# A change to a kernel

A Trainium2 kernel in Tile. Each change is traced through the code before it is run; then its result is given, and at the end why.

## The inputs

From the reference program:

~~~python
D_MODEL = 1024
BATCH = 1
SEQ = 1024
DEPTH = 2
DEC_BATCH = 1
DEC_SEQ = 32
PAST_LEN = 1024
CHUNK = 64
N_MIXERS = 2
N_SSM_LAYERS = (DEPTH + 1) // 2
N_ATTN_LAYERS = DEPTH // 2
SSM_GROUP = 16
SSM_GROUPS = D_MODEL // SSM_GROUP
SSM_STATE = 64
DT_MIN = 1e-3
DT_MAX = 1e-1
N_HEADS = 16
N_KV_HEADS = 4
HEAD_DIM = 64
ATTN_WIDTH = N_HEADS * HEAD_DIM
KV_WIDTH = N_KV_HEADS * HEAD_DIM
IDX_HEADS = 8
IDX_DIM = 64
TOPK_MAX = 256
Q_BLOCK = 128
ROT_DIM = HEAD_DIM // 4
ROPE_THETA = 500000.0
OFF_K = ATTN_WIDTH
OFF_V = OFF_K + KV_WIDTH
OFF_QI = OFF_V + KV_WIDTH
OFF_KI = OFF_QI + IDX_HEADS * IDX_DIM
OFF_WI = OFF_KI + IDX_DIM
IN_COLS = OFF_WI + IDX_HEADS
D_FF = 2816
CONV_W = 3
EPS = 1e-6
NEG = -1e30
kernel_name = "hybrid_s5_dsa_convffn_stream_step"
~~~

The reference program's inputs, by name, type and shape:

~~~text
x_prompt: float32 [1, 1024, 1024]
x_sample: float32 [1, 32, 1024]
state_ssm_re: float32 [1, 1, 64, 64]
state_ssm_im: float32 [1, 1, 64, 64]
cache_k: float32 [1, 1, 1024, 4, 64]
cache_v: float32 [1, 1, 1024, 4, 64]
cache_kidx: float32 [1, 1, 1024, 64]
cache_conv: float32 [2, 1, 2, 2816]
norm_mix: float32 [2, 1024]
norm_ffn: float32 [2, 1024]
ssm_lambda_re: float32 [1, 64, 64]
ssm_lambda_im: float32 [1, 64, 64]
ssm_log_dt: float32 [1, 64]
ssm_b_re: float32 [1, 64, 64, 16]
ssm_b_im: float32 [1, 64, 64, 16]
ssm_c_re: float32 [1, 64, 16, 64]
ssm_c_im: float32 [1, 64, 16, 64]
ssm_d: float32 [1, 1024]
ssm_w_glu: float32 [1, 1024, 2048]
ssm_b_glu: float32 [1, 2048]
attn_w_in: float32 [1, 1024, 2120]
attn_q_norm: float32 [1, 64]
attn_k_norm: float32 [1, 64]
attn_w_o: float32 [1, 1024, 1024]
ffn_w_up: float32 [2, 1024, 5632]
ffn_conv_w: float32 [2, 3, 2816]
ffn_conv_b: float32 [2, 2816]
ffn_w_down: float32 [2, 2816, 1024]
~~~

## The kernel

This version passes the check below. Parts that the changes do not touch are left out, as marked.

~~~python
import math
from contextlib import ExitStack, contextmanager
import numpy as np
import concourse.bass as bass
import concourse.tile as tile
from concourse import mybir
F32 = mybir.dt.float32
F32R = mybir.dt.float32r
I32 = mybir.dt.int32
AF = mybir.ActivationFunctionType
ALU = mybir.AluOpType
AX = mybir.AxisListType
PS = bass.MemoryType.PSUM
P = 128
D = 1024
KD = D // P
# ... lines 17 to 19 left out
BLK = 352
# ... lines 21 to 37 left out
MAGF = 12582912.0
# ... lines 39 to 44 left out
class Trunk:
    def __init__(self, tc, ctx, I, O):
        self.tc, self.nc, self.I, self.O = tc, tc.nc, I, O
        nc = self.nc
        self.const = ctx.enter_context(tc.tile_pool(name="const", bufs=1, reuse_waits="tile"))
        self.xp = ctx.enter_context(tc.tile_pool(name="xp", bufs=1, reuse_waits="tile"))
        self.ident = self.const.tile([P, P], F32, name="ident")
        nc.sync.dma_start(self.ident, I["c_ident"])
        self.ones = self.const.tile([P, 1], F32, name="ones")
        nc.vector.memset(self.ones, 1.0)
# ... lines 55 to 61 left out
        nc, I = self.nc, self.I
# ... lines 63 to 79 left out
    def ps(self, tag="mm"):
        return self.psp.tile([P, 512], F32, tag=tag, name="ps_" + tag, bufs={"mm": 6, "aux": 2, "s": 3, "t": 4, "o": 1}[tag])
    def open_psum(self, ctx):
        self.psp = ctx.enter_context(self.tc.tile_pool(name="psp", bufs=1, space=PS, reuse_waits="tile"))
    def load_vectors(self, pool):
        nc, I = self.nc, self.I
# ... lines 86 to 97 left out
        at = 0
# ... lines 99 to 107 left out
        for t in range(nt):
            n = min(P, total - t * P)
            ps = self.ps("aux")
            nc.tensor.transpose(ps[:, :n], rows[:n, t, :], self.ident[:n, :n])
# ... lines 112 to 115 left out
    def weight(self, view, pool=False):
# ... lines 117 to 122 left out
        if pool:
            nc.gpsimd.tensor_scalar(hi, raw, 1.0, 0.0, op0=ALU.mult, op1=ALU.add)
            nc.gpsimd.tensor_sub(lo, raw, hi.bitcast(F32))
        else:
            nc.scalar.copy(hi, raw)
            nc.vector.tensor_sub(lo, raw, hi.bitcast(F32))
        return hi, lo
    def product(self, ps, terms):
        nc = self.nc
        n = len(terms)
        for i, (wh, wl, xh, xl) in enumerate(terms):
# ... lines 134 to 136 left out
    def rsqrt(self, y, m, tmp, iters=3):
# ... lines 138 to 140 left out
        nc.vector.tensor_scalar(yi, yi, -1.0, float(MAGIC), op0=ALU.mult, op1=ALU.add)
        for _ in range(iters):
            nc.vector.tensor_mul(tmp, y, y)
            nc.vector.scalar_tensor_tensor(tmp, tmp, -0.5, m, op0=ALU.mult, op1=ALU.mult)
            nc.vector.scalar_tensor_tensor(y, tmp, 1.5, y, op0=ALU.add, op1=ALU.mult)
    def norm_block(self, b, gname, g0):
# ... lines 147 to 162 left out
        ps = self.ps("aux")
        for j, o in enumerate(range(0, BLK, P)):
            n = min(P, BLK - o)
            nc.tensor.matmul(ps[:n, j : j + 1], acc[:, o : o + n], self.ones, start=True, stop=True)
# ... lines 167 to 170 left out
        for j, o in enumerate(range(0, BLK, P)):
            n = min(P, BLK - o)
            nc.vector.tensor_scalar(ms[:n, j : j + 1], ps[:n, j : j + 1], 1.0 / D, EPS, op0=ALU.mult, op1=ALU.add)
        self.rsqrt(rs, ms, tm)
        pb = self.ps("aux")
        PX = (1, 3, 5)
        for j, o in enumerate(range(0, BLK, P)):
            n = min(P, BLK - o)
            nc.tensor.matmul(pb[:, o : o + n], rs[:n, j : j + 1].to_broadcast([n, P]), self.ident[:n, :n], start=True, stop=True)
        for k in range(KD):
            xn = self.sm.tile([P, BLK], F32, tag="nxn", name="nxn", bufs=self.nx)
            nc.vector.scalar_tensor_tensor(xn, self.xt[:, k, sl], self.col(gname, g0 + k), pb[:, :BLK], op0=ALU.mult, op1=ALU.mult)
            nc.scalar.copy(self.xh[k][:, sl], xn)
# ... lines 184 to 186 left out
    def load_x(self, raw, m):
        nc = self.nc
        for t0 in range(0, 9, 4):
            ps = self.ps("aux")
            n = min(4, 9 - t0) * P if t0 < 8 else TS
            for t in range(t0, min(t0 + 4, 9)):
                c = P if t < 8 else TS
                nc.tensor.transpose(ps[:, (t - t0) * P : (t - t0) * P + c], raw[:c, t], self.ident[:c, :c])
            nc.any.tensor_copy(self.xt[:, m, t0 * P : t0 * P + n], ps[:, :n])
    def store_block(self, pool, b):
# ... lines 197 to 200 left out
        for o, n in [(o, min(P, e - o)) for o in range(b * BLK, e, P)] + ([(TP, TS)] if b == NB - 1 else []):
            row = pool.tile([P, D], F32, tag="yrow", name="yrow", bufs=2)
            for h in range(2):
                ps = self.ps()
                for k in range(4):
                    nc.tensor.transpose(ps[:n, k * P : (k + 1) * P], self.xt[:, 4 * h + k, o : o + n], self.ident)
                nc.scalar.copy(row[:n, h * 512 : (h + 1) * 512], ps[:n, :])
            nc.sync.dma_start(yp[o : o + n] if o < TP else ys[:n], row[:n])
    def exp(self, pool, dst, x):
# ... lines 210 to 216 left out
        nc.vector.tensor_scalar(k, r, 1.0 / math.log(2.0), MAGF, op0=ALU.mult, op1=ALU.add)
        nc.vector.tensor_scalar_sub(k, k, MAGF)
        l2h = 0.693359375
        nc.vector.scalar_tensor_tensor(r, k, -l2h, r, op0=ALU.mult, op1=ALU.add)
        nc.vector.scalar_tensor_tensor(r, k, l2h - math.log(2.0), r, op0=ALU.mult, op1=ALU.add)
        nc.vector.tensor_scalar_mul(q, r, 1.0 / 5040.0)
        for c in (720.0, 120.0, 24.0, 6.0, 2.0, 1.0):
            nc.vector.scalar_tensor_tensor(q, q, 1.0 / c, r, op0=ALU.add, op1=ALU.mult)
        nc.vector.tensor_scalar_add(ki, k, 127.0)
        nc.vector.tensor_single_scalar(ki, ki, 23, op=ALU.logical_shift_left)
        nc.vector.scalar_tensor_tensor(dst, q, 1.0, ki.bitcast(F32), op0=ALU.add, op1=ALU.mult)
# ... lines 228 to 239 left out
    def ssm_loads(self, tmp):
        nc, I = self.nc, self.I
        G, N = 64, 64
        lam = tmp.tile([G, 2, N], F32, name="lam")
        ldt = tmp.tile([G, 1], F32, name="ldt")
# ... lines 245 to 247 left out
        hin = tmp.tile([G, 2, N], F32, name="hin")
        dsk = tmp.tile([G, 16], F32, name="dsk")
        gn = tmp.tile([G, 16], F32, name="gn")
        bb = tmp.tile([G, 3, N, 16], F32, name="bb")
        cc = tmp.tile([G, 16, 3, N], F32, name="cc")
# ... lines 253 to 259 left out
        for r, nm in enumerate(("re", "im", "re")):
# ... lines 261 to 268 left out
        for r, nm in enumerate(("re", "im", "re")):
            nc.sync.dma_start(cc[:, :, r], I["ssm_c_" + nm][0])
        return dict(lam=lam, ldt=ldt, hin=hin, dsk=dsk, gn=gn, bb=bb, cc=cc, x=x, xs=xs)
    def ssm_params(self, pool, tmp, ld):
        nc, I = self.nc, self.I
        G, N = 64, 64
        small = [G, N]
# ... lines 276 to 281 left out
        dt = tmp.tile([G, 1], F32, name="dt")
# ... lines 283 to 291 left out
        nc.vector.tensor_scalar(k, th, 1.0 / (2 * math.pi), MAGF, op0=ALU.mult, op1=ALU.add)
        nc.vector.tensor_scalar_sub(k, k, MAGF)
# ... lines 294 to 299 left out
        nc.vector.scalar_tensor_tensor(t1, k, -w1, th, op0=ALU.mult, op1=ALU.add)
        nc.vector.scalar_tensor_tensor(t1, k, -w2, t1, op0=ALU.mult, op1=ALU.add)
        nc.vector.scalar_tensor_tensor(r, k, -w3, t1, op0=ALU.mult, op1=ALU.add)
        nc.vector.tensor_sub(rl, t1, r)
        nc.vector.scalar_tensor_tensor(rl, k, -w3, rl, op0=ALU.mult, op1=ALU.add)
# ... lines 305 to 307 left out
        nc.vector.scalar_tensor_tensor(cs, r, -1.0, r, op0=ALU.mult, op1=ALU.max)
        nc.scalar.activation(sn, sn, AF.Sin)
        nc.scalar.activation(cs, cs, AF.Sin, scale=-1.0, bias=halfpi[:G])
        self.exp(tmp, mg, mg)
        pr = tmp.tile([G, 9, N], F32, name="pr")
        pi = tmp.tile([G, 9, N], F32, name="pi")
# ... lines 314 to 320 left out
        fr = tmp.tile([G, 1, N], F32, name="fr")
        fi = tmp.tile([G, 1, N], F32, name="fi")
# ... lines 323 to 331 left out
        nc.vector.tensor_mul(fi[:, 0], pi[:, 1], lre)
        nc.vector.tensor_mul(t2, nre, lim)
        nc.vector.tensor_sub(fi[:, 0], fi[:, 0], t2)
        nc.vector.tensor_mul(fi[:, 0], fi[:, 0], den)
        for n in (1, 2, 4):
            yr = pr[:, n : n + 1].to_broadcast([G, n, N])
            yi = pi[:, n : n + 1].to_broadcast([G, n, N])
            self.cmul(tmp, pr[:, n + 1 : 2 * n + 1], pi[:, n + 1 : 2 * n + 1], pr[:, 1 : n + 1], pi[:, 1 : n + 1], yr, yi)
        tr = tmp.tile([G, 34, 2, N], F32, tag="tr", name="tr")
        t = self.cmul(tmp, None, None, pr[:, 0:8], pi[:, 0:8], fr.to_broadcast([G, 8, N]), fi.to_broadcast([G, 8, N]))
        nc.vector.tensor_sub(tr[:, 0:8, 0], t[0], t[1])
        nc.scalar.copy(tr[:, 0:8, 1], tr[:, 0:8, 0])
        nc.vector.tensor_add(tr[:, 8:16, 1], t[2], t[3])
        nc.scalar.mul(tr[:, 8:16, 0], tr[:, 8:16, 1], -1.0)
        for h in range(2):
            nc.scalar.copy(tr[:, 16:24, h], pr[:, 1:9])
            nc.scalar.mul(tr[:, 24:32, h], pi[:, 1:9], -1.0)
        m8 = tmp.tile(small, F32, name="m8")
        nc.vector.tensor_mul(m8, mg, mg)
        nc.vector.tensor_mul(m8, m8, m8)
        for h in range(2):
            nc.vector.tensor_mul(tr[:, 32, h], m8, m8)
        nc.vector.tensor_copy(tr[:, 33], hin)
        smt = pool.tile([P, 34, G], F32, name="smt")
        slot = lambda s: 7 - s if s < 8 else (23 - s if s < 16 else s)
        for b0 in range(0, 34, 8):
            ps = self.ps()
            n = min(8, 34 - b0)
            for s in range(b0, b0 + n):
                o = slot(s) - b0
                nc.tensor.transpose(ps[:, o * G : (o + 1) * G], tr[:, s].rearrange("g h n -> g (h n)"), self.ident[:G, :G])
            nc.any.tensor_copy(smt[:, b0 : b0 + n], ps[:, : n * G].rearrange("p (s g) -> p s g", g=G))
        ka = float(np.round(4 / math.pi * 2**11) / 2**11)
        kb = 4 / math.pi - ka
        ra = tmp.tile(small, F32R, name="ra")
        rb = tmp.tile(small, F32, name="rb")
        pt = tmp.tile(small, F32, name="pt")
        st = tmp.tile(small, F32, name="st")
        t3 = tmp.tile(small, F32, name="t3")
        nc.vector.tensor_copy(ra, r)
        raf = ra.bitcast(F32)
        nc.vector.tensor_sub(rb, r, raf)
        nc.vector.tensor_scalar_mul(pt, raf, ka)
        nc.vector.tensor_scalar(t3, pt, MAGF, MAGF, op0=ALU.add, op1=ALU.subtract)
        nc.vector.tensor_sub(pt, pt, t3)
        nc.vector.tensor_scalar_mul(st, rl, 4 / math.pi)
        nc.vector.scalar_tensor_tensor(st, rb, 4 / math.pi, st, op0=ALU.mult, op1=ALU.add)
        nc.vector.scalar_tensor_tensor(st, raf, kb, st, op0=ALU.mult, op1=ALU.add)
        wo = tmp.tile([P, 3, 2, N], F32R, name="wo")
        wof = wo.bitcast(F32)
# ... lines 382 to 392 stand in the diff
        for r in range(3):
            nc.gpsimd.tensor_mul(bb[:, r], bb[:, r], gn.rearrange("g (n q) -> g n q", n=1).to_broadcast([G, N, 16]))
        bst, bsw, ca, cb = (pool.tile([P, G, 16], F32, name=n, tag=n) for n in ("bst", "bsw", "ca", "cb"))
        for dst, src, r0, perm, scale in (
            (bst, bb, 0, True, None), (bsw, bb, 1, True, None), (ca, cc, 0, False, sgn), (cb, cc, 1, False, None)):
            for h in range(2):
                ps = self.ps()
                for q in range(8):
                    if perm:
                        v = src.rearrange("g r n q -> g (r n) q")[:, r0 * N : (r0 + 2) * N, 8 * h + q]
                    else:
                        v = src.rearrange("g q r n -> g q (r n)")[:, 8 * h + q, r0 * N : (r0 + 2) * N]
                    nc.tensor.transpose(ps[:, q * G : (q + 1) * G], v, self.ident[:G, :G])
                o = dst[:, :, 8 * h : 8 * h + 8].rearrange("p g q -> p q g")
                i = ps.rearrange("p (q g) -> p q g", g=G)
                if scale is None:
                    nc.scalar.copy(o, i)
                else:
                    nc.scalar.mul(o, i, scale)
        dsg = tmp.tile([G, 16], F32, name="dsg")
        nc.vector.tensor_mul(dsg, dsk, gn)
        ps = self.ps()
        nc.tensor.transpose(ps[:16, :G], dsg, self.ident[:G, :G])
        dg = pool.tile([16, G], F32, name="dg")
        nc.vector.tensor_copy(dg, ps[:16, :G])
        flat = "g a b c -> g (a b c)"
        ld["free"] = bb.rearrange(flat), cc.rearrange(flat), tr.rearrange("g a b c -> g (a b c)")
        return dict(smt=smt, wo=wo, bst=bst, bsw=bsw, ca=ca, cb=cb, dg=dg)
    def _fill(self, pool, name, shape, v):
        t = pool.tile(shape, F32, name=name)
        self.nc.vector.memset(t, v)
        return t
    def ssm_input(self, tmp, ld, uT, wo):
        nc, I = self.nc, self.I
        x, xs = ld["x"], ld["xs"]
        ss = tmp.tile([P, KD, 8], F32, name="ss")
        ms = tmp.tile([P, 9], F32, name="msx")
        rs = tmp.tile([P, 9], F32, name="rsx")
        tm = tmp.tile([P, 9], F32, name="tmx")
        nc.vector.memset(ms[:, 8:9], 1.0)
        n = TS + 16
        junk = tmp.tile([P, 8, P], F32, tag="junk", name="junk", bufs=2)
        nc.scalar.activation(junk[:n].rearrange("p j f -> p (j f)"), xs, AF.Square, accum_out=ms[:n, 8:9])
        for o in range(KD):
            junk = tmp.tile([P, 8, P], F32, tag="junk", name="junk", bufs=2)
            nc.scalar.activation(junk, x[o], AF.Square)
            nc.vector.tensor_reduce(ss[:, o], junk, axis=AX.X, op=ALU.add)
        nc.vector.tensor_reduce(ms[:, 0:8], ss.rearrange("p o j -> p j o"), axis=AX.X, op=ALU.add)
        nc.vector.tensor_scalar(ms, ms, 1.0 / D, EPS, op0=ALU.mult, op1=ALU.add)
        self.rsqrt(rs, ms, tm)
        us = tmp.tile([n, D], F32, name="us")
        nc.vector.tensor_scalar_mul(us, xs, rs[:n, 8:9])
        u, um = [], []
        for o in range(KD):
            t = self.xp.tile([P, 8, 8, 16], F32, tag="xl", name="u", bufs=KD)
            (nc.gpsimd if o % 3 == 2 else nc.vector).tensor_mul(
                t.rearrange("p g j q -> p j g q"), x[o].rearrange("p j (g q) -> p j g q", q=16),
                rs[:, 0:8].rearrange("p (j a b) -> p j a b", a=1, b=1).to_broadcast([P, 8, 8, 16]))
            u.append(t)
        with self.tc.tile_pool(name="usd", bufs=1, space=bass.MemoryType.DRAM) as dp:
            usd = dp.tile([n, D], F32, name="usd")
            nc.sync.dma_start(usd, us)
            um = tmp.tile([96, 4, 8, 16], F32, name="um")
            v = usd.rearrange("(c j) (t g q) -> c t g j q", j=8, t=4, q=16)
            for c in range(6):
                for t in range(4):
                    nc.sync.dma_start(um[16 * c : 16 * c + 16, t], v[c, t])
        ps = self.ps("aux")
        for t in range(4):
            nc.tensor.transpose(ps[:, 96 * t : 96 * t + 96], um[:, t].rearrange("p j q -> p (j q)"), self.ident[:96, :96])
        nc.scalar.copy(uT, ps[:, :384].rearrange("p (t c g) -> p t c g", c=6, g=16))
        ws = []
        for o in range(KD):
            t = self.xp.tile([16, 3, P], F32R, tag="xh", name="wog", bufs=KD)
            for h in range(2):
                nc.gpsimd.dma_start(t[8 * h : 8 * h + 8], wo[64 * h + 8 * o : 64 * h + 8 * o + 8])
            ws.append(t)
        return u, ws
    def ssm(self):
        nc, I, O = self.nc, self.I, self.O
        C = 134
        with ExitStack() as ctx:
# ... lines 475 to 482 stand in the diff
                tz = [pool.tile([P, 8, P], F32, name=f"tz{i}") for i in range(2)]
                m8s = [pool.tile([P, 8, C], F32, name=f"m8{i}") for i in range(2)]
                sel = pool.tile([16, 3, 3 * C], F32R, name="sel")
                sraw = tmp.tile([16, 3, 3 * C], F32, name="sraw")
                nc.scalar.dma_start(sraw, I["c_sel"])
                nc.scalar.copy(sel, sraw)
                uT = pool.tile([P, 4, 6, 16], F32, name="uT")
                for t in tz:
                    nc.gpsimd.memset(t, 0.0)
                for t in m8s:
                    nc.gpsimd.memset(t[:, :, 0:6:5], 0.0)
                par = self.ssm_params(pool, tmp, ld)
                u, wo = self.ssm_input(tmp, ld, uT, par["wo"].rearrange("p v h n -> p v (h n)"))
            smt = par["smt"]
            mq = self._fill(pool, "mq", [P, 1], -0.25)
            sc2 = pool.tile([P, 1], F32, name="sc2")
            bi2 = pool.tile([P, 1], F32, name="bi2")
# ... lines 500 to 505 stand in the diff
            def taps(o):
                gs = slice(8 * o, 8 * o + 8)
                bc = lambda v: v.rearrange("p d (g q) -> p g d q", q=1).to_broadcast([P, 8, 8, 16])
                bg = lambda v: v.rearrange("p g (d q) -> p g d q", d=1).to_broadcast([P, 8, 8, 16])
                ix = wk.tile([P, 8, 8, 16], F32, tag="ix", name="ix", bufs=2)
                tt = wk.tile([P, 8, 8, 16], F32, tag="tt", name="tt", bufs=1)
                nc.gpsimd.tensor_mul(tt, bc(smt[:, 8:16, gs]), bg(par["bsw"][:, gs]))
                nc.vector.tensor_mul(ix, bc(smt[:, 0:8, gs]), bg(par["bst"][:, gs]))
                nc.vector.tensor_add(ix, ix, tt)
                cp = wk.tile([P, 8, 9, 16], F32, tag="cp", name="cp", bufs=2)
                tt = wk.tile([P, 8, 8, 16], F32, tag="tt", name="tt", bufs=1)
                nc.gpsimd.tensor_mul(tt, bc(smt[:, 24:32, gs]), bg(par["cb"][:, gs]))
                nc.scalar.copy(cp[:, :, 0, :], par["ca"][:, gs])
                nc.vector.tensor_mul(cp[:, :, 1:9, :], bc(smt[:, 16:24, gs]), bg(par["ca"][:, gs]))
                nc.vector.tensor_add(cp[:, :, 1:9, :], cp[:, :, 1:9, :], tt)
                cps = wk.tile([P, 8, 8, 16], F32, tag="cps", name="cps", bufs=2)
                nc.sync.dma_start(cps[0:64], cp[64:128, :, 1:9, :])
                nc.sync.dma_start(cps[64:128], cp[0:64, :, 1:9, :])
                m8 = m8s[o % 2]
                for a, b in ((1, 5), (6, C)):
                    nc.gpsimd.tensor_scalar(
                        m8[:, :, a:b], smt[:, 32, gs].rearrange("p (g c) -> p g c", c=1).to_broadcast([P, 8, b - a]), 1.0, 0.0, op0=ALU.mult, op1=ALU.add)
                return dict(ix=ix, cp=cp, cps=cps, m8=m8, tz=tz[o % 2], inm=[])
            def maps(o, d):
                ix, cp = d["ix"], d["cp"]
                gs = slice(8 * o, 8 * o + 8)
                kr = wk.tile([16, 8, P], F32, tag="kr", name="kr", bufs=1)
                dgi = wk.tile([16, 8, 16], F32, tag="dgi", name="dgi", bufs=1)
                nc.gpsimd.tensor_mul(
                    dgi, self.ident[:16, :16].rearrange("p (g q) -> p g q", g=1).to_broadcast([16, 8, 16]),
                    par["dg"][:, gs].rearrange("p (g q) -> p g q", q=1).to_broadcast([16, 8, 16]))
                for h in range(2):
                    ps = self.ps("aux")
                    for g in range(4):
                        nc.tensor.matmul(ps[:16, g * P : (g + 1) * P], ix[:, 4 * h + g, 7], cp[:, 4 * h + g, 0:8, :], start=True, stop=True)
                    nc.scalar.copy(kr[:, 4 * h : 4 * h + 4], ps[:16].rearrange("p (g s) -> p g s", s=P))
                nc.gpsimd.tensor_add(kr[:, :, 0:16], kr[:, :, 0:16], dgi)
                for j in range(8):
                    nc.sync.dma_start(d["tz"][16 * j : 16 * j + 16, :, 16 * j : P], kr[:, :, 0 : P - 16 * j])
                for h in range(2):
                    inm = wk.tile([P, 4, 192], F32, tag="inm", name="inm", bufs=3)
                    ps = self.ps("aux")
                    for g in range(4):
                        nc.tensor.transpose(ps[:, g * P : (g + 1) * P], ix[:, 4 * h + g].rearrange("p d q -> p (d q)"), self.ident)
                    v = ps.rearrange("p (g s) -> p g s", s=P)
                    nc.scalar.copy(inm[:, :, 0:P], v)
                    nc.scalar.copy(inm[:, :, P:192], v[:, :, 0:64])
                    d["inm"].append(inm)
            def angles(o, s):
                g0 = G0[s]
                ng = min(3, 8 - g0)
                W, W2 = ng * C, W3(ng)
# ... lines 558 to 570 stand in the diff
                nc.scalar.activation(cos, v3(pb), AF.Abs)
                nc.scalar.activation(sin, v3(pb), AF.Abs, bias=mq)
                nc.scalar.activation(cos, cos, AF.Sin, scale=-2 * math.pi, bias=self.halfpi)
                nc.scalar.activation(sin, sin, AF.Sin, scale=sc2, bias=bi2)
                pu = self.ps()
                for g in range(ng):
                    nc.tensor.transpose(pu[:, g * P : (g + 1) * P], u[o][:, g0 + g].rearrange("p j q -> p (j q)"), self.ident)
                ut = wk.tile([P, 3, C], F32, tag="ut", name="ut", bufs=3)[:, :ng]
                a = o % 2 * 8 + g0
                nc.gpsimd.tensor_copy(ut[:, :, 0:6], uT[:, o // 2, :, a : a + ng].rearrange("p c g -> p g c"))
                nc.scalar.copy(ut[:, :, 6:], pu[:, : ng * P].rearrange("p (g c) -> p g c", c=P))
                return dict(o=o, s=s, g0=g0, ng=ng, gg=gg, v3=v3, cs=cs, cos=cos, sin=sin, ut=ut)
            def states(d, w):
                g0, ng, ut, v3 = w["g0"], w["ng"], w["ut"], w["v3"]
                p1, p2 = self.ps(), self.ps()
                for g in range(ng):
                    inm = d["inm"][(g0 + g) // 4][:, (g0 + g) % 4]
                    nc.tensor.matmul(p1[:, g * C : (g + 1) * C], inm[:, 0:P], ut[:, g], start=True, stop=True)
                    nc.tensor.matmul(p2[:, g * C : (g + 1) * C], inm[:, 64:192], ut[:, g], start=True, stop=True)
                ga = wk.tile([P, 3, C], F32, tag="ga", name="ga", bufs=2)[:, :ng]
                gb = wk.tile([P, 3, C], F32, tag="gb", name="gb", bufs=1)[:, :ng]
                nc.scalar.copy(ga[:, :, 0], smt[:, 33, w["gg"]])
                gc = ga[:, :, 1:]
                nc.vector.tensor_mul(gc, v3(p1)[:, :, 1:], w["cos"][:, :, 1:])
                nc.vector.tensor_mul(gb[:, :, 1:], v3(p2)[:, :, 1:], w["sin"][:, :, 1:])
                nc.vector.tensor_add(gc, gc, gb[:, :, 1:])
                en = wk.tile([P, 3, C], F32, tag="en", name="en", bufs=2)[:, :ng]
                nc.vector.tensor_tensor_scan(flat(en), flat(d["m8"][:, g0 : g0 + ng]), flat(ga), 0.0, op0=ALU.mult, op1=ALU.add)
                pp = wk.tile([P, 2, 3, C + 1], F32, tag="pp", name="pp", bufs=2)[:, :, :ng]
                pc, pq = pp[:, 0], pp[:, 1]
                nc.gpsimd.memset(pp[:, :, :, 0:1], 0.0)
                nc.vector.tensor_mul(pp[:, :, :, 1:], en.rearrange("p (s g) c -> p s g c", s=1).to_broadcast([P, 2, ng, C]), w["cs"])
                nc.gpsimd.tensor_copy(fcs[:, :, :, w["gg"]].rearrange("p s f g -> p s g f"), pp[:, :, :, 5 : C + 1 : C - 5])
                w["pc"], w["pq"] = pc, pq
            yo = {}
            def outputs(d, w):
                o, g0, ng, ut = w["o"], w["g0"], w["ng"], w["ut"]
                if g0 == 0:
                    yo[o] = wk.tile([P, 8, C], F32, tag="yo", name="yo", bufs=2)
                py = self.ps()
                for g in range(ng):
                    oy = py[:, g * C : (g + 1) * C]
                    nc.tensor.matmul(oy, d["tz"][:, g0 + g], ut[:, g], start=True, stop=False)
                    nc.tensor.matmul(oy, d["cp"][:, g0 + g, 1:9, :].rearrange("p d q -> p (d q)"), w["pc"][:, g, 0:C], start=False, stop=False)
                    nc.tensor.matmul(oy, d["cps"][:, g0 + g].rearrange("p d q -> p (d q)"), w["pq"][:, g, 0:C], start=False, stop=True)
                nc.scalar.copy(yo[o][:, g0 : g0 + ng], w["v3"](py))
            def rows(o):
                last = o == KD - 1
                zo = wk.tile([P, 8, C], F32, tag="cp" if last else "zo", name="zo", bufs=2 if last else 1)
                for i in range(8):
# ... lines 621 to 624 left out
                x = wk.tile([P, T], F32, tag="zt", name="zt", bufs=1)
# ... lines 626 to 628 left out
                nc.scalar.copy(xh, x)
# ... lines 630 to 636 left out
            for i, (o, s) in enumerate(subs):
# ... lines 638 to 645 left out
                if o + 1 < KD:
                    if s == 0:
                        ops[o + 1] = taps(o + 1)
                        if o == KD - 2:
                            first = self.glu_first(pool, wk)
                    if s == 1:
                        maps(o + 1, ops[o + 1])
                    if (o, s) == (1, 2):
                        self.load_vectors(wk)
            outputs(ops[KD - 1], ws[len(subs) - 1])
            ps = self.ps("aux")
            nc.tensor.matmul(ps[:, :P], fcs[:, 0].rearrange("p f g -> p (f g)"), self.ident, start=True, stop=False)
            nc.tensor.matmul(ps[:, :P], fcs[:, 1].rearrange("p f g -> p (f g)"), swap, start=False, stop=True)
            fin = wk.tile([P, P], F32, tag="dgi", name="fin", bufs=1)
            nc.vector.tensor_copy(fin, ps[:, :P])
            for f, nm in enumerate(("sample", "prompt")):
                nc.gpsimd.dma_start(O["ssm_re_" + nm][0, 0], fin[64 * f : 64 * f + 64, 0:64])
                nc.gpsimd.dma_start(O["ssm_im_" + nm][0, 0], fin[64 * f : 64 * f + 64, 64:128])
            rows(KD - 1)
            first()
    def glu_weight(self, new, m, half, e=None):
        nc = self.nc
        w = self.I["ssm_w_glu"][0].rearrange("(k g q) f -> q g k f", g=8, q=16)
        c = half * D + m * P
        raw, hi, lo = (new(i) for i in range(3))
        for k in range(KD):
            (e or nc.sync).dma_start(raw[:, k], w[:, :, k, c : c + P])
        nc.scalar.copy(hi, raw)
        nc.vector.tensor_sub(lo, raw, hi.bitcast(F32))
        return hi, lo
    def glu_first(self, pool, wk):
        nc = self.nc
        rooms = (((wk, "tt", 1), (pool, "bst", 1), (pool, "bsw", 1)), ((wk, "ix", 2), (pool, "ca", 1), (pool, "cb", 1)))
        def new(half):
            def tile(i):
                p, tag, bufs = rooms[half][i]
                return p.tile([P, KD, P], F32R if i else F32, tag=tag, name=f"g{i}", bufs=bufs)
            return tile
        ws = [self.glu_weight(new(half), 0, half, nc.gpsimd if half else None) for half in range(2)]
        def products():
            self.first = [[self.ps()[:, :BLK] for _ in ws] for _ in range(NB)]
            for ks in (range(KD - 1), (KD - 1,)):
                for b in range(NB):
                    for ps, w in zip(self.first[b], ws):
                        self.glu_part(ps, w, b, ks)
        return products
    def glu_part(self, ps, w, b, ks):
        nc = self.nc
        hi, lo = w
        sl = slice(b * BLK, (b + 1) * BLK)
        for k in ks:
            xh, xl = self.xh[k][:, sl], self.xl[k][:, sl]
            nc.tensor.matmul(ps, hi[:, k], xh, start=(k == 0), stop=False)
            nc.tensor.matmul(ps, hi[:, k], xl, start=False, stop=False)
            nc.tensor.matmul(ps, lo[:, k], xh, start=False, stop=(k == KD - 1))
    def glu(self, after_block):
        nc, I = self.nc, self.I
        xp = I["x_prompt"][0].rearrange("(t p) f -> p t f", p=P)
        with self.tc.tile_pool(name="glu", bufs=2, reuse_waits="tile") as gp:
            def weight(m, half):
                def tile(i):
                    n = f"gw{m % 2}" if i else "graw"
                    return gp.tile([P, KD, P], F32R if i else F32, tag=n, name=n, bufs=4 if i else 2)
                return self.glu_weight(tile, m, half, nc.gpsimd if m == 1 and half else None)
            def residual(m):
                raw = gp.tile([P, 9, P], F32, tag="xcol", name="xcol")
                nc.sync.dma_start(raw[:, 0:8], xp[:, :, m * P : (m + 1) * P])
# ... lines 713 to 719 stand in the diff
                x = residual(m)
                if m == AHEAD:
                    self.behind.append(self.loaded)
                for b in range(NB):
                    sl = slice(b * BLK, (b + 1) * BLK)
                    if m:
                        pa, pg = sums = [self.ps()[:, :BLK] for _ in ws]
                        for ps, w in zip(sums, ws):
                            self.glu_part(ps, w, b, range(KD))
                    else:
                        pa, pg = self.first[b]
                    if b == 0:
                        self.load_x(x, m)
                    sg = gp.tile([P, BLK], F32, tag="sg", name="sg")
                    nc.scalar.activation(sg, pg, AF.Sigmoid, bias=self.col("b_glu", KD + m))
                    nc.vector.scalar_tensor_tensor(sg, pa, self.col("b_glu", m), sg, op0=ALU.add, op1=ALU.mult)
                    nc.vector.tensor_add(self.xt[:, m, sl], self.xt[:, m, sl], sg)
                    if m == KD - 1:
                        after_block(b)
    def project(self, ps, t, w, kw, a, b):
        o, n = self.toks[t]
        for k in range(KD):
            hi, lo = w[k // kw]
            c = k % kw
            xh, xl = self.xh[k][:, o : o + n], self.xl[k][:, o : o + n]
            self.nc.tensor.matmul(ps, xh, hi[:, c, a:b], start=(k == 0), stop=False)
            self.nc.tensor.matmul(ps, xh, lo[:, c, a:b], start=False, stop=False)
            self.nc.tensor.matmul(ps, xl, hi[:, c, a:b], start=False, stop=(k == KD - 1))
    def open_spares(self):
        rooms = (
            ("nacc0", ("cosk", 144), ("sink", 144), ("gaink", 64)),
            ("nacc1", ("wi", 72), ("ksh", 32), ("ksl", 32), ("rki", 32), ("ki0", 128)),
            ("nsq", ("cosq", 144), ("sinq", 144), ("gainq", 64)),
            ("nsq", ("ssk", 36), ("krs", 36), ("tmk", 36), ("wc0", 1), ("wc1", 1), ("ki1", 128)),
            ("nxn", ("rot", 192), ("fold", 128)),
            ("nxn", ("qs", 256)),
        )
        self.spares, self.turns = {}, {"ki": 0}
        for tag, *parts in rooms:
            t = self.sm.tile([P, BLK], F32, tag=tag, name="room", bufs={"nsq": self.nq, "nxn": self.nx}.get(tag, 1))
            o = 0
            for name, n in parts:
                self.spares[name] = t[:, o : o + n]
                for late, early in (("ssq", "fold"), ("tmq", "wi")):
                    if name == early:
                        self.spares[late] = t[:, o : o + 144]
                o += n
    def spare(self, name, shape):
        v = self.spares[name]
        if len(shape) == 2:
# ... lines 770 to 782 left out
    def split_rows(self, hi, lo, ps):
        nc = self.nc
        nc.scalar.copy(hi, ps)
        nc.vector.tensor_sub(lo, ps, hi.bitcast(F32))
    def stack(self, dst, ps):
        nc = self.nc
        nc.scalar.copy(dst, ps)
        nc.vector.tensor_sub(dst[64:128], ps[64:128], dst[64:128].bitcast(F32))
    def attn_inputs(self, ctx):
        nc, I = self.nc, self.I
# ... lines 793 to 800 left out
        W = I["attn_w_in"][0].rearrange("(k p) f -> p k f", p=P)
# ... lines 802 to 811 left out
        with ExitStack() as pctx:
# ... lines 813 to 816 left out
            for nm, src in (("q", "attn_q_norm"), ("k", "attn_k_norm")):
                g = self.spare("gain" + nm, [64])
                nc.sync.dma_start(g, I[f"attn_{nm}_norm"][0:1].to_broadcast([P, 64]))
                c, s = (self.spare(n + nm, [NT, 16]) for n in ("cos", "sin"))
                row = lambda a, b: g[:, a:b].rearrange("p (t c) -> p t c", t=1).to_broadcast([P, NT, b - a])
# ... lines 822 to 840 left out
    def index_scores(self, ip, W, OQI, OKI, cos, sin, sc):
        nc, I, O = self.nc, self.I, self.O
# ... lines 843 to 850 left out
        tab = lambda v, t, n, h: v[:n, t : t + 1].to_broadcast([n, h, 16])
        def keys(t, ps):
            o, n = self.toks[t]
            ki = self.spare(self.turn("ki"), [2, 64])
            nc.scalar.copy(ki[:n], ps[:n, 0:64].rearrange("p (d c) -> p d c", d=1).to_broadcast([n, 2, 64]))
            nc.scalar.mul(wi[:n, t], ps[:n, 64:72], 8.0**-0.5)
            self.rotary(nc.vector, rki[:n], ki[:n], tab(cos, t, n, 2), tab(sin, t, n, 2))
            nc.sync.dma_start((O["kidx_prompt"][0, 0, o : o + n] if t < 8 else O["kidx_sample"][0, 0]), ki[:n, 0])
            def rest():
                pt = self.ps("aux")
                nc.tensor.transpose(pt[:, :n], ki[:n].rearrange("p d c -> p (d c)"), self.ident[:n, :n])
# ... lines 862 to 866 left out
        def queries(t, ps, h0):
            n = self.toks[t][1]
            qi = ip.tile([P, 4, 2, 64], F32, tag="qi", name="qi", bufs=2)
            nc.scalar.copy(qi[:n], ps[:n, :256].rearrange("p (h d c) -> p h d c", d=1, c=64).to_broadcast([n, 4, 2, 64]))
            self.rotary(nc.vector, rqi[:n], qi[:n].rearrange("p h d c -> p (h d) c"), tab(cos, t, n, 8), tab(sin, t, n, 8))
            def rest():
                pt = self.ps("aux")
                for h in range(4):
                    nc.tensor.transpose(pt[:, h * n : (h + 1) * n], qi[:n, h].rearrange("p d c -> p (d c)"), self.ident[:n, :n])
# ... lines 876 to 888 left out
        def prompt_logits(t, q, h0, hs):
            for h in hs:
                for c0 in range(0, ext[t], 512):
# ... lines 892 to 897 left out
                    else:
                        nc.vector.scalar_tensor_tensor(s, r, g, s, op0=ALU.mult, op1=ALU.add)
        wk = [(0, 3), (3, 6), (6, 8)]
        wa = [self.weight(W[:, a:b, OQI + 256 : OKI + 72]) for a, b in wk]
# ... lines 902 to 916 left out
        sums = []
# ... lines 918 to 931 left out
        def sample_split(j, kr):
            pt = self.ps("aux")
            for i in range(2):
                nc.tensor.transpose(pt[:, i * P : (i + 1) * P], kr[:, i].rearrange("p d c -> p (d c)"), self.ident)
            k2 = ip.tile([P, 2, 264], F32R, tag="raw", name="k2", bufs=RB)
            self.split_rows(k2[:, 0, 0:256], k2[:, 1, 0:256], pt[:, 0:256])
            for i, own in enumerate((ksh, ksl)):
                nc.scalar.copy(k2[:, i, 256:264], own[:, 8 * j : 8 * j + 8])
            return k2
        def sample_sum(j, rs):
# ... lines 942 to 945 left out
            if j == 3:
                s8 = ip.tile([P, 264], F32, tag="r", name="s8", bufs=3)
                nc.scalar.copy(s8, sums[0][:, 0:264])
# ... lines 949 to 966 left out
        for i, (t, h0) in enumerate(todo):
# ... lines 968 to 990 left out
    def select(self, mp, wk, sc):
# ... lines 992 to 999 left out
        junk = [wk.tile([P, T], BF, tag="r", name="junk", bufs=3) for _ in range(3)]
# ... lines 1001 to 1003 left out
        for i, nm in enumerate(("cnt", "need", "thr", "key", "m", "cand", "up", "val", "x")):
# ... lines 1005 to 1007 left out
        for i, t in enumerate(ts):
            nc.vector.memset(d["thr"][:, i : i + 1], 2 * K - ext[t] if i < ns else K)
        def count(x):
            for i, t in enumerate(ts):
# ... lines 1012 to 1015 left out
                else:
                    turn[0] ^= 1
                    nc.vector.tensor_scalar(junk[turn[0]][: rows(t), : ext[t]], v, c, 0.0, op0=ALU.is_ge, op1=ALU.add, accum_out=o)
# ... lines 1019 to 1037 left out
        for i, t in enumerate(ts):
            self.found[t] = dict(sc=sc[t][: rows(t)], sign=i < ns, **{nm: cut(d[nm], i) for nm in ("val", "need", "key", "m", "up")})
    def make_mask(self, t, tile):
# ... lines 1041 to 1050 left out
        def above():
            nc.vector.tensor_scalar(gt, sc, v, 0.0, op0=ALU.is_gt, op1=ALU.add, accum_out=need)
        above()
        if d["sign"]:
            nc.vector.tensor_scalar(d["up"], need, 256.0, 1.0, op0=ALU.is_ge, op1=ALU.mult)
            nc.vector.tensor_tensor(d["key"], d["key"], d["up"], op=ALU.add)
            nc.vector.tensor_tensor(d["val"], d["key"], d["m"], op=ALU.bitwise_xor)
            above()
        nc.vector.tensor_scalar(eq, sc, v, 1.0, op0=ALU.is_equal, op1=ALU.mult)
        nc.vector.tensor_tensor_scan(c, eq, eq, 0.0, op0=ALU.add, op1=ALU.max)
        nc.vector.tensor_scalar(need, need, -1.0, 256.0, op0=ALU.mult, op1=ALU.add)
        nc.vector.scalar_tensor_tensor(eq, c, need, eq, op0=ALU.is_le, op1=ALU.mult)
        nc.gpsimd.tensor_add(eq, gt, eq)
        nc.gpsimd.tensor_scalar(self.mask[t][:n], eq, self.BIG, -self.BIG, op0=ALU.mult, op1=ALU.add)
# ... lines 1065 to 1067 left out
    def pool_split(self, hi, lo, x):
        nc = self.nc
        if HIA:
            nc.scalar.copy(hi, x)
        else:
            nc.gpsimd.tensor_scalar(hi, x, 1.0, 0.0, op0=ALU.mult, op1=ALU.add)
        nc.gpsimd.tensor_sub(lo, x, hi.bitcast(F32))
    def columns(self, wk, ws, a, beside):
        nc = self.nc
        raws = [wk.tile([P, 3, 4, 64], F32, tag="raw", name="raw", bufs=RB) for _ in ws]
        for t in range(a, a + 3):
            n = self.toks[t][1]
            for w, raw in zip(ws, raws):
# ... lines 1081 to 1085 left out
                beside(nc.scalar.copy(dst, ps[:n, :256]).ins)
# ... lines 1087 to 1094 left out
    def heads(self, wk, raw, a, tab, ss, pool=True):
# ... lines 1096 to 1098 left out
        sq = wk.tile([P, 12, 64], F32, tag="kl", name="sq")
# ... lines 1100 to 1108 left out
        if n > 1:
            nc.vector.tensor_reduce(ss[:, 4 * a : 4 * a + 12], sq[:, :, 0:n], axis=AX.X, op=ALU.add)
        else:
            nc.gpsimd.tensor_copy(ss[:, 4 * a : 4 * a + 12], sq[:, :, 0])
        nc.gpsimd.tensor_mul(r3[:, :, 16:64], r3[:, :, 16:64], gain[:, 16:64].rearrange("p (t c) -> p t c", t=1).to_broadcast([P, 12, 48]))
        bc = lambda v: v[:, a : a + 3].rearrange("p t (h c) -> p t h c", h=1).to_broadcast([P, 3, 4, 16])
        self.rotary(nc.gpsimd, self.spare("rot", [3, 4, 16]), raw, bc(cos), bc(sin))
        return r3
    def project_heads(self, wk, jobs, W, tabs, pool, beside=lambda ins: None):
        nc, O = self.nc, self.O
        at = {"k": 1024, "v": 1280}
# ... lines 1120 to 1126 left out
        for a in range(0, 9, 3):
            for j, raw, s in zip(jobs, self.columns(wk, ws, a, beside), ss):
                if j == "v":
                    self.rows_out(nc.scalar, raw, a, ((self.vd[0:TP], self.vd[TP:T]), (rows(O["v_prompt"]), rows(O["v_sample"]))))
                elif j == "k":
                    rs, tm = self.spare("krs", [36]), self.spare("tmk", [36])
                    r3 = self.heads(wk, raw, a, tabs["k"], s, False)
                    s, r = (v[:, 4 * a : 4 * a + 12] for v in (s, rs))
                    nc.vector.tensor_scalar(s, s, 1.0 / 64.0, EPS, op0=ALU.mult, op1=ALU.add)
                    self.rsqrt(r, s, tm[:, 4 * a : 4 * a + 12])
                    nc.gpsimd.tensor_mul(r3, r3, r.rearrange("p (t c) -> p t c", c=1).to_broadcast([P, 12, 64]))
                    self.rows_out(nc.sync, raw, a, ((self.kd[0:TP], self.kd[TP:T]), (rows(O["k_prompt"]), rows(O["k_sample"]))))
                else:
                    self.queries_out(wk, raw, a, tabs["q"], s, j)
# ... lines 1141 to 1144 left out
    def queries_out(self, wk, raw, a, tab, ss, g):
        self.heads(wk, raw, a, tab, ss)
        self.rows_out(self.nc.sync, raw, a, ((self.qd[0:TP, g], self.qd[TP:T, g]),))
    def attend(self, kp, ap):
        nc, I = self.nc, self.I
# ... lines 1150 to 1156 left out
        nc.vector.tensor_copy(identr, self.ident)
        for tag, shape, bufs, dt in (
            ("kh", [P, T], 2, F32R), ("kl", [P, T], 2, F32R), ("vr", [P, 9, 64], 2, F32), ("q", [P, 512], 2, F32R),
            ("kr", [P, 9, 2, 64], 1, F32), ("qr", [P, 4, 64], 2, F32), ("qp", [P, 4, 2, 64], QPB, F32R)):
            kp.tile(shape, dt, tag=tag, name=tag, bufs=bufs)
        late, started = [], []
        def keys(g, sample):
# ... lines 1164 to 1183 left out
            for t0 in range(0, nt, 4):
# ... lines 1185 to 1187 left out
                for t in range(t0, t1):
                    m = min(P, n - t * P)
                    nc.tensor.transpose(ps[:, (t - t0) * P : (t - t0) * P + m], kr[:m, t].rearrange("p d c -> p (d c)"), self.ident[:m, :m])
                self.split_rows(kh[:, t0 * P : t0 * P + e], kl[:, t0 * P : t0 * P + e], ps[:, :e])
            return kh, kl, vr
        def queries(g, i):
# ... lines 1194 to 1202 left out
            nc.scalar.copy(q[:, : 4 * n], ps[:, : 4 * n])
            return q
        def softmax(qs, kh, kl, x, m, scale, sums):
# ... lines 1206 to 1209 left out
            for j, q in enumerate(qs):
                pr = ap.tile([P, T], F32, tag="p", name="p", bufs=PB)
                prs.append(pr)
                for c, (c0, c1) in enumerate(cuts):
# ... lines 1214 to 1216 left out
                    nc.vector.tensor_tensor_reduce(
                        pr[:, c0:c1], ps[:, : c1 - c0], m[:, c0:c1], 1.0, -3.0e38, op0=ALU.add, op1=ALU.max, accum_out=mx[:, j, c : c + 1])
                if j % GR == GR - 1 or j == n - 1:
# ... lines 1220 to 1222 left out
                    nc.vector.scalar_tensor_tensor(mx[:, a:b, 3], mx[:, a:b, 0], -1.0, scale(a, b), op0=ALU.mult, op1=ALU.mult)
# ... lines 1224 to 1227 left out
        def values(prs, vr, outs, x):
# ... lines 1229 to 1237 left out
            for t0 in range(0, nk, per):
# ... lines 1239 to 1241 left out
                for t in ts:
                    m = min(P, x - t * P)
                    for j, pr in enumerate(prs):
                        c = (t - t0) * w + j * P
                        nc.tensor.transpose(ps[:m, c : c + P], pr[:, t * P : t * P + m], self.ident)
# ... lines 1247 to 1251 left out
                else:
                    nc.scalar.copy(pt[:rows, :e], ps[:rows, :e])
# ... lines 1254 to 1258 left out
        def finish(po, n, cols, rsrc):
            u = ap.tile([P, 2, P], F32, tag="ou", name="ou", bufs=2)[:, :, :n]
            if RC:
                r = ap.tile([P, 2, P], F32, tag="ot", name="ot", bufs=2)[:, :, :n]
                nc.scalar.copy(r, rsrc)
# ... lines 1264 to 1266 left out
            for j in range(2):
                hi, lo = self.xh[k0 + j][:, o : o + n], self.xl[k0 + j][:, o : o + n]
                nc.scalar.copy(hi, u[:, j])
# ... lines 1270 to 1275 left out
        for s, (g, i) in enumerate(steps):
# ... lines 1277 to 1295 left out
        def mask_of(s):
            if s < len(steps) and steps[s][1] not in made:
                made.add(steps[s][1])
                self.make_mask(steps[s][1], scratch)
        def scores(s, j):
# ... lines 1301 to 1311 left out
                sums = ap.tile([P, 4], F32, tag="sums", name="sums", bufs=3)
# ... lines 1313 to 1315 left out
            if i < 8:
# ... lines 1317 to 1319 left out
                if j == 1:
                    nc.vector.reciprocal(sums, sums)
                    d["L"] = ap.tile([P, 4, 64], F32, tag="L", name="L", bufs=2)
                    nc.vector.tensor_copy(d["L"], sums.rearrange("p (h c) -> p h c", c=1).to_broadcast([P, 4, 64]))
            else:
# ... lines 1325 to 1327 left out
                nc.vector.tensor_copy(d["L"][:, 0], sums[:, 0:1].to_broadcast([P, 64]))
        def outputs(s, j):
# ... lines 1330 to 1336 left out
            if i < 8:
                values(d[j], vr, [(half(r)[:, j * P : (j + 1) * P], lambda v, r=r: v[:, r * P : (r + 1) * P]) for r in range(2)], ext[i])
                if j == 1:
                    pr = self.ps(XT)
                    for k in range(2):
                        nc.tensor.transpose(pr[:, k * P : (k + 1) * P], L[:, 2 * k : 2 * k + 2].rearrange("p r c -> p (r c)"), self.ident)
                    pj = lambda v: v.rearrange("p (j q) -> p j q", j=2)
                    finish(pj(po[:, 0:256]), P, (2 * g, i * P), pj(pr[:, 0:256]))
            else:
# ... lines 1346 to 1349 left out
                nc.tensor.transpose(px[0:64, 0:P], L[:, 0], self.ident)
                rr = ap.tile([P, 2, TS], F32, tag="rr", name="rr", bufs=1)
                for r in range(2):
                    nc.scalar.copy(rr[64 * r : 64 * r + 64], odd(r)(px[0:64, 0:P]))
# ... lines 1354 to 1356 left out
        for a, u in enumerate(units + [None] * 2):
# ... lines 1358 to 1368 left out
    def out_proj(self, after_block):
        nc, I = self.nc, self.I
        wo = I["attn_w_o"][0].rearrange("(k p) f -> p k f", p=P)
        w = {}
        def one(m, b):
            if m not in w:
                w[m] = self.weight(wo[:, :, m * P : (m + 1) * P])
# ... lines 1376 to 1388 left out
    def ffn(self, layer, after_block, pool=None):
        nc, I = self.nc, self.I
# ... lines 1391 to 1395 left out
        with ExitStack() as ctx:
# ... lines 1397 to 1416 left out
            def conv_in(u, b):
                ps = products(u["wa"], b)
                for co, n, to in cuts[b]:
                    nc.scalar.copy(u["a"][:, co + 2 : co + 2 + n], ps[:, to - b * BLK : to - b * BLK + n])
            def conv(u, c0=0, c1=AW - 2):
                a, c, f = u["a"], u["c"][:, c0:c1], u["f"]
                w = lambda j: self.col("conv_w", (layer * 3 + j) * NF + f)
                nc.vector.tensor_scalar(c, a[:, c0 + 2 : c1 + 2], w(2), self.col("conv_b", layer * NF + f), op0=ALU.mult, op1=ALU.add)
                nc.vector.scalar_tensor_tensor(c, a[:, c0 + 1 : c1 + 1], w(1), c, op0=ALU.mult, op1=ALU.add)
                nc.vector.scalar_tensor_tensor(c, a[:, c0:c1], w(0), c, op0=ALU.mult, op1=ALU.add)
# ... lines 1427 to 1430 left out
            def gate(u, b, bv):
                for co, n, to in cuts[b]:
# ... lines 1433 to 1435 left out
                    nc.scalar.copy(hh, h)
# ... lines 1437 to 1477 left out
            for s in range(4):
                nc.tensor.transpose(ps[:NF, s * P : (s + 1) * P], tails[:, :, s], self.ident)
# ... lines 1480 to 1486 left out
def trunk(tc, I, O):
    with ExitStack() as ctx:
# ... lines 1489 to 1503 left out
                k.attend(kp, c.enter_context(tc.tile_pool(name="at", bufs=1, reuse_waits="tile")))
        with ExitStack() as c:
# ... lines 1506 to 1510 left out
            st = []
            k.ffn(1, lambda b: k.store_block(st[0], b), lambda x: st.append(x.enter_context(tc.tile_pool(name="st", bufs=1, reuse_waits="tile"))))
def host_constants():
    f = np.float32
    ident = np.eye(P, dtype=f)
# ... lines 1516 to 1523 left out
    return {
        "c_cos": lay(np.concatenate([c, c], 1)),
        "c_sin": lay(np.concatenate([-s, s], 1)),
        "c_ident": ident,
        "c_fold": np.tile(np.eye(TS, dtype=f), (4, 4)),
        "c_swap": np.roll(ident, 64, axis=0),
# ... lines 1530 to 1545 left out
def kernel(**inputs):
# ... lines 1547 to 1551 left out
    arrays, I, O = {}, {}, {}
    for name, a in given.items():
        arrays[f"in_{name}_dram"] = a
        I[name] = nc.dram_tensor(f"in_{name}_dram", a.shape, mybir.dt.from_np(a.dtype), kind="ExternalInput").ap()
# ... lines 1556 to 1561 left out
~~~

## The check

Each version is built for the chip and then run in the instruction-level simulator with its race detector on. The run must end, and the outputs must be finite and agree with the reference within bounds. A version can fail by a data race, a semaphore race, a deadlock, NaN or inf, wrong values, a read of memory that it has not written, or a refusal by the build. The simulator fills memory that was never written with NaN and refuses most reads of bytes that still belong to an earlier tile. Tile gives a tile its slot at its first write; tiles of one tag take their slots in the order in which the code first writes them, while other ready work may be reordered; a deadlock over slots is found when the kernel is built.

## Change 1, to the kernel above

~~~diff
--- before.py
+++ after.py
@@ -382,11 +382,11 @@
         two = lambda v: v.rearrange("g (h n) -> g h n", h=1).to_broadcast([G, 2, N])
         nc.vector.tensor_copy(wo[:G, 1], two(pt))
         nc.scalar.mul(wo[G:, 1], two(pt), 0.0)
-        nc.scalar.copy(wo[:G, 0], wof[:G, 1])
+        nc.scalar.mul(wo[:G, 0], wof[:G, 1], -1.0)
         nc.vector.tensor_sub(pt, pt, wof[:G, 1, 0])
         nc.vector.tensor_add(st, st, pt)
         nc.vector.tensor_copy(wo[:G, 2], two(st))
-        nc.vector.tensor_scalar_add(t3, st, -2e-5)
+        nc.vector.tensor_scalar(t3, st, -1.0, 2e-5, op0=ALU.mult, op1=ALU.add)
         nc.scalar.copy(wo[G:, 0], two(t3))
         nc.vector.tensor_sub(st, st, wof[:G, 2, 0])
         nc.scalar.copy(wo[G:, 2], two(st))
@@ -475,8 +475,9 @@
             pool = ctx.enter_context(self.tc.tile_pool(name="ssm", bufs=1, reuse_waits="tile"))
             with self.tc.tile_pool(name="ssmt", bufs=1, reuse_waits="tile") as tmp:
                 ld = self.ssm_loads(tmp)
-                ngi = pool.tile([P, P], F32R, name="ngi")
-                nc.vector.tensor_scalar_mul(ngi, self.ident, -1.0)
+                big = pool.tile([16, 2, P], F32R, name="big")
+                for i, v in enumerate((MAGF, -MAGF)):
+                    nc.vector.tensor_scalar(big[:, i], self.ident[:16], 0.0, v, op0=ALU.mult, op1=ALU.add)
                 swap = pool.tile([P, P], F32, name="swap")
                 nc.sync.dma_start(swap, I["c_swap"])
                 fcs = pool.tile([P, 2, 2, 64], F32, name="fcs")
@@ -500,6 +501,8 @@
             nc.vector.tensor_scalar_mul(sc2, self.sgn, -2 * math.pi)
             nc.vector.tensor_scalar_mul(bi2, self.sgn, math.pi / 2)
             wk = ctx.enter_context(self.tc.tile_pool(name="ssmw", bufs=1, reuse_waits="tile"))
+            ones = wk.tile([16, 3 * C], F32R, tag="kk", name="ones", bufs=1)
+            nc.vector.tensor_scalar(ones, self.ident[:16, 0:1].to_broadcast([16, 3 * C]), 0.0, 1.0, op0=ALU.mult, op1=ALU.add)
             G0 = (0, 3, 6)
             W3 = lambda ng: ng * C
             flat = lambda v: v.rearrange("p g c -> p (g c)")
@@ -558,13 +561,11 @@
                 v3 = lambda t: t[:, :W].rearrange("p (g c) -> p g c", c=C)
                 gg = slice(8 * o + g0, 8 * o + g0 + ng)
                 w, st = wo[o], sel[:, s, :W2]
-                pa = self.ps()
-                nc.tensor.matmul(pa[:, :W2], w[:, 0], st, start=True, stop=True)
-                kk = wk.tile([P, 3 * C], F32R, tag="kk", name="kk", bufs=1)
-                nc.vector.tensor_scalar(kk[:, :W2], pa[:, :W2], MAGF, MAGF, op0=ALU.add, op1=ALU.subtract)
                 pb = self.ps()
-                nc.tensor.matmul(pb[:, :W2], w[:, 1], st, start=True, stop=False)
-                nc.tensor.matmul(pb[:, :W2], ngi, kk[:, :W2], start=False, stop=False)
+                nc.tensor.matmul(pb[:, :W2], big[0:1, 0], ones[0:1, :W2], start=True, stop=False)
+                nc.tensor.matmul(pb[:, :W2], w[:, 0], st, start=False, stop=False)
+                nc.tensor.matmul(pb[:, :W2], big[0:1, 1], ones[0:1, :W2], start=False, stop=False)
+                nc.tensor.matmul(pb[:, :W2], w[:, 1], st, start=False, stop=False)
                 nc.tensor.matmul(pb[:, :W2], w[:, 2], st, start=False, stop=True)
                 cs = wk.tile([P, 2, 3, C], F32, tag="cs", name="cs", bufs=3)[:, :, :ng]
                 cos, sin = cs[:, 0], cs[:, 1]
@@ -713,7 +714,7 @@
                 self.loaded = nc.sync.dma_start(raw[:TS, 8], I["x_sample"][0, :, m * P : (m + 1) * P]).ins
                 return raw
             gp.tile([P, KD, P], F32R, tag="gw0", name="gw0", bufs=4)
-            gp.tile([P, P - 24], F32, name="pad", bufs=1)
+            gp.tile([P, 2 * P - 24], F32, name="pad", bufs=1)
             for m in range(KD):
                 if m != 1:
                     ws = [weight(max(m, 1), half) for half in range(2)]
~~~

### Trace

1. The diff, hunk by hunk.
- Hunk 1: `wo[:G, 0]` becomes the negated `wof[:G, 1]`; `t3`, copied into `wo[G:, 0]`, becomes `-st + 2e-5`. Same tiles and shapes.
- Hunk 2: `ngi` [128,128] is removed; `big` [16,2,128] F32R is added in pool `ssm`, written by two VectorE ops.
- Hunk 3: `ones` [16,402] F32R is added in `ssmw` under tag `kk`, bufs=1, written once.
- Hunk 4: in `angles`, `pa`, its matmul and `kk` are removed; the group into `pb` (tag `mm`) has five matmuls, two with one-partition operands.
- Hunk 5: `pad` in pool `glu` grows from 104 to 232 floats.

2. What the old code computed. Call the high part of `pt` h and the rest of the angle l. `wo[:,1]` holds h on partitions 0:64 and 0 on 64:128. `wo[:,0]` held h and l − 2e-5. `wo[:,2]` holds the high and low parts of l. `ssm_input` copies partitions `64*h + 8*o` onward into rows `8*h` onward, so for o=0 the rows are 0:8 and 64:72, and for o=7 56:64 and 120:128. With c the entry of `sel`, `pa` = c·(h + l − 2e-5), `kk` = round(`pa`), and `pb` = c·h − kk + c·l. The contents of `c_sel` are in lines left out.

3. What the new group computes. Write y = c·(h + l − 2e-5) and M = `MAGF` = 12582912 = 1.5·2^23.
- Matmul 1, `start=True`: M·1 = M.
- Matmul 2: adds `w[:, 0]`ᵀ`st` = −y. With fp32 accumulation the spacing near M is 1, so PSUM holds M − round(y).
- Matmul 3: adds −M, leaving −round(y) exactly.
- Matmuls 4 and 5: add c·h and c·l.

The result is c·h − round(y) + c·l, the old value. Are the signs of hunk 1 consistent? `-1.0 * wof[:G, 1]` gives −h, and `st * -1.0 + 2e-5` gives −(l − 2e-5); both halves are negated. Ties go to even in both forms, since M is even and the rounding is symmetric.

4. Does the rounding really happen at matmul 2? The Trainium skill, "TensorE: Matmul & The Clock Gate", states that accumulation into PSUM is FP32 and that matmuls start and end in program order. The sum therefore passes through M − y before −M arrives. |y| must stay under 2^22: `pt` is reduced by `pt - t3` to at most 0.5, and c would have to reach millions to break this; the old `kk` line needed the same bound. If the rows of matmul 2 were rounded one by one onto M, round(y) could be off by 1, giving |pb| above 0.5 and a `Sin` argument outside its former range. The matmul forms `lhsT.T @ rhs` across the array and adds one output element to PSUM, so one rounding is expected.

5. Are the constants exact in F32R? M has the mantissa 1.1 in binary, two bits, and 1.0 has one; any mantissa cut keeps both. `ident * 0.0 + v` is v as long as `ident` is finite, and it is loaded from `c_ident` in `__init__`. Negating an already rounded h in `nc.scalar.mul(wo[:G, 0], wof[:G, 1], -1.0)` loses nothing.

6. Who writes the new operands before the first read? `big[:, 0]` and `big[:, 1]` are written over 16 partitions × 128 columns, from `self.ident[:16]` of shape [16,128]. The reads are `big[0:1, 0]` and `big[0:1, 1]`, [1,128] each. `ones` is written over all 3·134 = 402 columns. For s=0 and s=1, ng=3 and W2=402; for s=2, g0=6, ng=2 and W2=268. Both lie inside the written range and inside the 512 floats of a bank. Both writers output F32R on VectorE, the form that the removed `ngi` line had.

7. Legality of the K=1 matmuls. Both operands start at partition 0, both are F32R, M=128 output partitions, and the widths 402 and 268 are even. `start=True` on matmul 1 covers all four quadrants and columns 0:W2, the same columns as the four later ones, so every written-bit is set before the first accumulate and no second `start=True` touches that bank.

8. Row tiles in one bank? The Trainium skill, "PSUM — Partial Sum Buffer", warns that two TensorE writes from different row tiles of one tiling mode into one bank × quadrant collide. The operands here are `big[0:1]`, `ones[0:1]`, `w` [16,3,128] and `sel` [16,…]. All start at partition 0 with K ≤ 32, so all five matmuls sit in row group 0. The change removes the only K=128 member, `ngi`. The TensorE neighbours are the transposes into `pu`, a separate live tile with its own bank.

9. Waits removed with `pa` and `kk`. Gone are VectorE's wait on the `pa` matmul, TensorE's wait on `kk`, and the slot reuse of `kk` between trips. None of these guarded other data: `w` and `sel` are still tracked reads, and the ScalarE `Abs` reads of `pb` depend on the group's writes. Tag `mm` loses one tile per `angles`, which leaves `pb`, `pu`, `p1`, `p2`, `py` sharing 6 slots. Pressure falls, and each tile's readers depend only on its own group and earlier work.

10. Tag `kk`, bufs=1. `ones` holds the single slot from its write until the last `angles(7, 2)`. A second tile of that tag would wait for that slot, and would deadlock if one of those `angles` depended on it. The only other printed use was the removed line; `glu_first` uses `tt`, `ix`, `bst`, `bsw`, `ca`, `cb`, `fin` uses `dgi`, and `rows` uses `cp`, `zo`, `zt`. Lines 621 to 645 are partly left out and `load_vectors(wk)` too. The write of `ones` waits only for the bytes freed by `ssmt`, whose readers were traced earlier.

11. Space. `ngi` took 512 bytes per partition and `big` takes 2·128·4 = 1024, so `ssm` grows by 512 bytes. Tag `kk` stays at 402·4 = 1608 bytes. `pad` goes from 416 to 928 bytes, also +512. The SBUF total cannot be formed from the printed lines. The equal growth has a reading: `glu_first` leaves weights in the `ssm` and `ssmw` slots, which the `first` products read up to the end of `ssm`, and `pad` shifts the later `glu` tiles by the same 512 bytes, keeping their placement relative to those rooms. `pad` is never written or read, so it brings no access of its own.

12. Weighing. No fault certain on any schedule was found. The arithmetic reproduces the old reduction, provided PSUM rounds to fp32 after each matmul. The possible faults, in the order they would be met: a build refusal for the extra 512 bytes or for the one-partition F32R matmul, then wrong values if the rounding at M were not taken. The riskiest new access is `nc.tensor.matmul(pb[:, :W2], w[:, 0], st, start=False, stop=False)` adding onto M; it is closed by the preceding `start=True` matmul over the same 128 partitions and W2 columns. The forecast is that the version passes.

Verdict before the run: it passes the check (chance of passing: 77 in 100).

### Result

The version passed the check.

## Why change 1 passed

A near version failed with a data race:

~~~text
PsumBankConflict: PSUM bank conflict (core 0): PE WRITE(ps_mm_630) and the earlier PE WRITE(ps_mm_630) both use PSUM bank 3, partitions 0-31, and nothing orders them: the earlier instruction is PE instruction #105 and engine PE is only synchronized with PE instructions through #99. PSUM collision: two Tensor Engine matmuls from different row tiles (stationary operands at SBUF partitions 0 and 32, tiling mode 32x128) write the same PSUM bank quadrant (partitions 0-127 and 0-127) without ordering. The PE array runs different row tiles of one tiling mode concurrently; on trn2 this is NRT error 1004 (PSUM_COLLISION) at 4 or more fp32 columns per matmul and silently wrong sums at 1-2 columns.
[cut]
~~~

From that version to this one (the hunks that bear on the fault; one other is left out):

~~~diff
--- before.py
+++ after.py
@@ -476,6 +476,7 @@
             with self.tc.tile_pool(name="ssmt", bufs=1, reuse_waits="tile") as tmp:
                 ld = self.ssm_loads(tmp)
-                big = pool.tile([P, P], F32R, name="big")
-                nc.vector.tensor_scalar(big, self.ident, 0.0, MAGF, op0=ALU.mult, op1=ALU.add)
+                big = pool.tile([16, 2, P], F32R, name="big")
+                for i, v in enumerate((MAGF, -MAGF)):
+                    nc.vector.tensor_scalar(big[:, i], self.ident[:16], 0.0, v, op0=ALU.mult, op1=ALU.add)
                 swap = pool.tile([P, P], F32, name="swap")
                 nc.sync.dma_start(swap, I["c_swap"])
@@ -501,8 +502,6 @@
             nc.vector.tensor_scalar_mul(bi2, self.sgn, math.pi / 2)
             wk = ctx.enter_context(self.tc.tile_pool(name="ssmw", bufs=1, reuse_waits="tile"))
-            ones = wk.tile([64, 3 * C], F32R, tag="kk", name="ones", bufs=1)
-            for i, v in enumerate((1.0, -1.0)):
-                nc.vector.tensor_scalar(
-                    ones[32 * i : 32 * i + 32], self.ident[32 * i : 32 * i + 32, 0:1].to_broadcast([32, 3 * C]), 0.0, v, op0=ALU.mult, op1=ALU.add)
+            ones = wk.tile([16, 3 * C], F32R, tag="kk", name="ones", bufs=1)
+            nc.vector.tensor_scalar(ones, self.ident[:16, 0:1].to_broadcast([16, 3 * C]), 0.0, 1.0, op0=ALU.mult, op1=ALU.add)
             G0 = (0, 3, 6)
             W3 = lambda ng: ng * C
@@ -564,7 +563,7 @@
                 w, st = wo[o], sel[:, s, :W2]
                 pb = self.ps()
-                nc.tensor.matmul(pb[:, :W2], big[0:1], ones[0:1, :W2], start=True, stop=False)
+                nc.tensor.matmul(pb[:, :W2], big[0:1, 0], ones[0:1, :W2], start=True, stop=False)
                 nc.tensor.matmul(pb[:, :W2], w[:, 0], st, start=False, stop=False)
-                nc.tensor.matmul(pb[:, :W2], big[32:33], ones[32:33, :W2], start=False, stop=False)
+                nc.tensor.matmul(pb[:, :W2], big[0:1, 1], ones[0:1, :W2], start=False, stop=False)
                 nc.tensor.matmul(pb[:, :W2], w[:, 1], st, start=False, stop=False)
                 nc.tensor.matmul(pb[:, :W2], w[:, 2], st, start=False, stop=True)
~~~

The weak point is the five-matmul group into `pb`, all writing one PSUM bank. The deciding rule comes from the Trainium skill, "PSUM — Partial Sum Buffer", and the near version's message repeats it: matmuls from different row tiles of one tiling mode run concurrently and must not write the same bank quadrant unordered. The near version subtracted `MAGF` through `big[32:33], ones[32:33, :W2]`, taking the sign from a -1.0 block on partitions 32 to 63 of `ones`. The message names stationary operands at partitions 0 and 32, tiling mode 32x128, bank 3; both writes go to one tile, `ps_mm_630`, and `big[32:33]` is the only stationary operand of the group at partition 32, while the message does not say which matmul at partition 0 is the other one.

The passing version moves the sign into the free dimension of `big` (`big[:, i]` for `(MAGF, -MAGF)`) and reads `big[0:1, 1], ones[0:1, :W2]`. All five matmuls then start at partition 0 with at most 16 contraction rows, one row tile, so program order suffices. That order also carries the arithmetic: `MAGF` lands first under `start=True`, the negated `w[:, 0]` product rounds to an integer against it, and `-MAGF` is added afterwards. Rounding of this float32r accumulation on the chip: not run.

The trace in hindsight. Step 8 decided it: every operand of the `pb` group starts at partition 0, the property the near version lost. Steps 2 and 4 rested on the left-out `c_sel`, step 10 on the left-out parts of `rows` and `load_vectors`, and step 11's reading of `pad` was a guess, with the SBUF total unformed. The pass settles that the build accepts 512 extra bytes in each of two pools (1024 − 512 for `big` in `ssm`, 928 − 416 for `pad` in `glu`) and the one-partition float32r matmuls, that tag `kk` gave no slot deadlock, and that the simulator's rounding at `MAGF` gives values within bounds. It settles nothing about that rounding on the chip.

To carry over. When small-K matmuls are added to an accumulation group in one PSUM bank, check the start partition of each operand: a start at 32 beside starts at 0 in the same tiling mode is a different row tile, and queue order does not separate its writes.
